# Expert stage: token-row gathers moved to a four-slot ring and issued six blocks ahead, with SBUF re-laid out to make room

A Trainium2 kernel in raw Bass, reviewed for correctness before it was run.

## The reference

~~~python
import jax, jax.numpy as jnp
from jax import lax
import numpy as np
D_MODEL = 1024
BATCH = 1
SEQ = 1024
DEPTH = 1
DEC_BATCH = 8
DEC_SEQ = 1
PAST_LEN = 8192
PAGE_SIZE = 128
HGRN_HEADS = 4
HGRN_DK = 128
HGRN_DV = 128
HGRN_KEY_WIDTH = HGRN_HEADS * HGRN_DK
HGRN_VAL_WIDTH = HGRN_HEADS * HGRN_DV
CHUNK = 32
CONV_WIDTH = 512
CONV_K = 3
IN_WIDTH = 2 * HGRN_KEY_WIDTH + 2 * HGRN_VAL_WIDTH + 3 * CONV_WIDTH + 2 * D_MODEL
N_EXPERTS = 64
TOP_K = 8
N_GROUPS = 8
TOPK_GROUPS = 4
EXPERT_FF = 256
SHARED_FF = 256
ROUTED_SCALE = 2.5
MOE_BLOCK = 128
NORM_EPS = 1e-6
kernel_name = "hgrn2_shortconv_moe_adaln_decode_step"
def _split_points():
    sizes = (HGRN_KEY_WIDTH, HGRN_KEY_WIDTH, HGRN_VAL_WIDTH, HGRN_VAL_WIDTH,
             CONV_WIDTH, CONV_WIDTH, CONV_WIDTH, D_MODEL, D_MODEL)
    return list(np.cumsum(sizes)[:-1])
def rmsnorm(x, g):
    xf = x.astype(jnp.float32)
    y = xf * lax.rsqrt(jnp.mean(xf * xf, axis=-1, keepdims=True) + NORM_EPS)
    return (y * g.astype(jnp.float32)).astype(x.dtype)
def swiglu(x, w_gate, w_up, w_down):
    return (jax.nn.silu(x @ w_gate) * (x @ w_up)) @ w_down
def hgrn2_chunked(q, k, v, log_f, s0):
    B, T, H, _ = q.shape
    pad = (-T) % CHUNK
    n_chunks = (T + pad) // CHUNK
    def to_chunks(a):
        a = jnp.pad(a, ((0, 0), (0, pad), (0, 0), (0, 0)))
        return a.reshape(B, n_chunks, CHUNK, H, a.shape[-1]).transpose(1, 0, 3, 2, 4)
    q, k, v, log_f = (to_chunks(a) for a in (q, k, v, log_f))
    b = jnp.cumsum(log_f, axis=3)
    b_last = b[:, :, :, -1:, :]
    q_in = q * jnp.exp(b)
    k_in = k * jnp.exp(-b)
    k_end = k * jnp.exp(b_last - b)
    causal = jnp.tril(jnp.ones((CHUNK, CHUNK), dtype=bool))
    att = jnp.where(causal, jnp.einsum("nbhtd,nbhsd->nbhts", q_in, k_in), 0.0)
    o_intra = jnp.einsum("nbhts,nbhsv->nbhtv", att, v)
    def step(S, xs):
        q_c, k_c, v_c, decay = xs
        o_c = jnp.einsum("bhtd,bhdv->bhtv", q_c, S)
        S = decay[..., None] * S + jnp.einsum("bhsd,bhsv->bhdv", k_c, v_c)
        return S, o_c
    s_fin, o_inter = lax.scan(step, s0, (q_in, k_end, v, jnp.exp(b_last[:, :, :, 0, :])))
    o = (o_intra + o_inter).transpose(1, 0, 3, 2, 4).reshape(B, n_chunks * CHUNK, H, -1)[:, :T]
    return o, s_fin
def hgrn2_branch(q_raw, f_raw, i_raw, g_raw, s0, lb, head_g):
    B, T, _ = q_raw.shape
    split_heads = lambda a, d: a.astype(jnp.float32).reshape(B, T, HGRN_HEADS, d)
    lb_h = lb.reshape(HGRN_HEADS, HGRN_DK)
    f = lb_h + (1.0 - lb_h) * jax.nn.sigmoid(split_heads(f_raw, HGRN_DK))
    q = jax.nn.silu(split_heads(q_raw, HGRN_DK))
    o, s_new = hgrn2_chunked(q, 1.0 - f, split_heads(i_raw, HGRN_DV), jnp.log(f), s0.astype(jnp.float32))
    o = rmsnorm(o, head_g) * jax.nn.silu(split_heads(g_raw, HGRN_DV))
    return o.reshape(B, T, HGRN_VAL_WIDTH).astype(q_raw.dtype), s_new.astype(s0.dtype)
def short_conv_branch(b_gate, c_gate, v, buf0, w_conv, b_conv):
    u = c_gate * v
    buf = jnp.concatenate([buf0.astype(u.dtype), u], axis=1)
    T = u.shape[1]
    conv = sum((buf[:, j:j + T] * w_conv[j] for j in range(CONV_K)), b_conv)
    return b_gate * conv, buf[:, T:]
def route(h, w_router, router_bias):
    T = h.shape[0]
    scores = jax.nn.sigmoid((h @ w_router).astype(jnp.float32))
    sel = scores + router_bias.astype(jnp.float32)
    grp = sel.reshape(T, N_GROUPS, N_EXPERTS // N_GROUPS)
    grp_score = lax.top_k(grp, 2)[0].sum(-1)
    _, top_g = lax.top_k(grp_score, TOPK_GROUPS)
    gmask = jax.nn.one_hot(top_g, N_GROUPS, dtype=jnp.float32).sum(1)
    emask = jnp.repeat(gmask, N_EXPERTS // N_GROUPS, axis=1) > 0
    _, top_i = lax.top_k(jnp.where(emask, sel, -jnp.inf), TOP_K)
    w = jnp.take_along_axis(scores, top_i, axis=1)
    w = w / jnp.sum(w, axis=-1, keepdims=True) * ROUTED_SCALE
    return top_i, w.astype(h.dtype)
def routed_experts(h, top_i, top_w, w_gate, w_up, w_down):
    T, D = h.shape
    A = T * TOP_K
    n_blocks = (A + N_EXPERTS * (MOE_BLOCK - 1)) // MOE_BLOCK
    n_rows = n_blocks * MOE_BLOCK
    e_flat = top_i.reshape(A).astype(jnp.int32)
    tok_flat = jnp.repeat(jnp.arange(T, dtype=jnp.int32), TOP_K)
    w_flat = top_w.reshape(A)
    order = jnp.argsort(e_flat)
    e_sorted = e_flat[order]
    counts = jnp.bincount(e_flat, length=N_EXPERTS).astype(jnp.int32)
    padded = (counts + MOE_BLOCK - 1) // MOE_BLOCK * MOE_BLOCK
    pad_end = jnp.cumsum(padded)
    pad_start = pad_end - padded
    start = jnp.cumsum(counts) - counts
    dest = pad_start[e_sorted] + jnp.arange(A, dtype=jnp.int32) - start[e_sorted]
    row_tok = jnp.full((n_rows,), T, jnp.int32).at[dest].set(tok_flat[order])
    row_w = jnp.zeros((n_rows,), h.dtype).at[dest].set(w_flat[order])
    blk_exp = jnp.minimum(
        jnp.searchsorted(pad_end, jnp.arange(n_blocks, dtype=jnp.int32) * MOE_BLOCK, side="right"),
        N_EXPERTS - 1)
    h_pad = jnp.concatenate([h, jnp.zeros((1, D), h.dtype)], axis=0)
    def block(args):
        tok, e = args
        return swiglu(h_pad[tok], w_gate[e], w_up[e], w_down[e])
    out = lax.map(block, (row_tok.reshape(n_blocks, MOE_BLOCK), blk_exp))
    out = out.reshape(n_rows, D) * row_w[:, None]
    return jax.ops.segment_sum(out, row_tok, num_segments=T + 1)[:T]
def layer(x, c, s_hgrn, s_conv, lb, p):
    B, T, D = x.shape
    mod = jax.nn.silu(c) @ p["w_ada"] + p["b_ada"]
    sh1, sc1, g1, sh2, sc2, g2 = [m[:, None, :] for m in jnp.split(mod, 6, axis=-1)]
    h = rmsnorm(x, p["norm_mix_g"]) * (1.0 + sc1) + sh1
    proj = h @ p["w_in"]
    qa, fa, ia, ga, bb, cc, vb, mga, mgb = jnp.split(proj, _split_points(), axis=-1)
    ya, s_hgrn_new = hgrn2_branch(qa, fa, ia, ga, s_hgrn, lb, p["hgrn_norm_g"])
    yb, s_conv_new = short_conv_branch(bb, cc, vb, s_conv, p["conv_w"], p["conv_b"])
    mixed = (jax.nn.sigmoid(mga) * (ya @ p["w_out_hgrn"])
             + jax.nn.sigmoid(mgb) * (yb @ p["w_out_conv"]))
    x = x + g1 * (mixed @ p["w_o"])
    h2 = (rmsnorm(x, p["norm_ffn_g"]) * (1.0 + sc2) + sh2).reshape(B * T, D)
    top_i, top_w = route(h2, p["w_router"], p["router_bias"])
    ffn = (routed_experts(h2, top_i, top_w, p["w_exp_gate"], p["w_exp_up"], p["w_exp_down"])
           + swiglu(h2, p["w_sh_gate"], p["w_sh_up"], p["w_sh_down"]))
    x = x + g2 * ffn.reshape(B, T, D)
    return x, s_hgrn_new, s_conv_new
def setup_inputs(seed: int = 0) -> dict:
    key = jax.random.key(seed)
    ks = jax.random.split(key, 32)
    nrm = lambda k, shape, scale: jax.random.normal(k, shape, jnp.float32) * scale
    D = D_MODEL
    return {
        "x_prompt": nrm(ks[0], (BATCH, SEQ, D), 1.0),
        "x_sample": nrm(ks[1], (DEC_BATCH, DEC_SEQ, D), 1.0),
        "state_hgrn": nrm(ks[2], (DEPTH, DEC_BATCH, HGRN_HEADS, HGRN_DK, HGRN_DV), 0.3),
        "state_conv": nrm(ks[3], (DEPTH, DEC_BATCH, CONV_K - 1, CONV_WIDTH), 1.0),
        "c_prompt": nrm(ks[4], (BATCH, D), 1.0),
        "c_sample": nrm(ks[5], (DEC_BATCH, D), 1.0),
        "w_ada": nrm(ks[6], (DEPTH, D, 6 * D), 0.5 * D ** -0.5),
        "b_ada": nrm(ks[7], (DEPTH, 6 * D), 0.02),
        "norm_mix_g": 1.0 + nrm(ks[8], (DEPTH, D), 0.02),
        "norm_ffn_g": 1.0 + nrm(ks[9], (DEPTH, D), 0.02),
        "w_in": nrm(ks[10], (DEPTH, D, IN_WIDTH), D ** -0.5),
        "lb_logits": nrm(ks[11], (DEPTH + 1, HGRN_KEY_WIDTH), 0.3),
        "hgrn_norm_g": 1.0 + nrm(ks[12], (DEPTH, HGRN_HEADS, HGRN_DV), 0.02),
        "conv_w": nrm(ks[13], (DEPTH, CONV_K, CONV_WIDTH), CONV_K ** -0.5),
        "conv_b": nrm(ks[14], (DEPTH, CONV_WIDTH), 0.02),
        "w_out_hgrn": nrm(ks[15], (DEPTH, HGRN_VAL_WIDTH, D), HGRN_VAL_WIDTH ** -0.5),
        "w_out_conv": nrm(ks[16], (DEPTH, CONV_WIDTH, D), CONV_WIDTH ** -0.5),
        "w_o": nrm(ks[17], (DEPTH, D, D), D ** -0.5),
        "w_router": nrm(ks[18], (DEPTH, D, N_EXPERTS), D ** -0.5),
        "router_bias": nrm(ks[19], (DEPTH, N_EXPERTS), 0.01),
        "w_exp_gate": nrm(ks[20], (DEPTH, N_EXPERTS, D, EXPERT_FF), D ** -0.5),
        "w_exp_up": nrm(ks[21], (DEPTH, N_EXPERTS, D, EXPERT_FF), D ** -0.5),
        "w_exp_down": nrm(ks[22], (DEPTH, N_EXPERTS, EXPERT_FF, D), EXPERT_FF ** -0.5),
        "w_sh_gate": nrm(ks[23], (DEPTH, D, SHARED_FF), D ** -0.5),
        "w_sh_up": nrm(ks[24], (DEPTH, D, SHARED_FF), D ** -0.5),
        "w_sh_down": nrm(ks[25], (DEPTH, SHARED_FF, D), SHARED_FF ** -0.5),
        "final_norm_g": 1.0 + nrm(ks[26], (D,), 0.02),
    }
def reference(x_prompt, x_sample, state_hgrn, state_conv, c_prompt, c_sample,
              w_ada, b_ada, norm_mix_g, norm_ffn_g, w_in, lb_logits, hgrn_norm_g,
              conv_w, conv_b, w_out_hgrn, w_out_conv, w_o, w_router, router_bias,
              w_exp_gate, w_exp_up, w_exp_down, w_sh_gate, w_sh_up, w_sh_down, final_norm_g):
    lb_all = jnp.cumsum(jax.nn.softmax(lb_logits.astype(jnp.float32), axis=0), axis=0)
    bp = x_prompt.shape[0]
    xp, xs = x_prompt, x_sample
    zero_h = jnp.zeros((bp, HGRN_HEADS, HGRN_DK, HGRN_DV), x_prompt.dtype)
    zero_c = jnp.zeros((bp, CONV_K - 1, CONV_WIDTH), x_prompt.dtype)
    hp_list, cp_list, hs_list, cs_list = [], [], [], []
    for l in range(DEPTH):
        p = {
            "w_ada": w_ada[l], "b_ada": b_ada[l], "norm_mix_g": norm_mix_g[l], "norm_ffn_g": norm_ffn_g[l],
            "w_in": w_in[l], "hgrn_norm_g": hgrn_norm_g[l], "conv_w": conv_w[l], "conv_b": conv_b[l],
            "w_out_hgrn": w_out_hgrn[l], "w_out_conv": w_out_conv[l], "w_o": w_o[l],
            "w_router": w_router[l], "router_bias": router_bias[l],
            "w_exp_gate": w_exp_gate[l], "w_exp_up": w_exp_up[l], "w_exp_down": w_exp_down[l],
            "w_sh_gate": w_sh_gate[l], "w_sh_up": w_sh_up[l], "w_sh_down": w_sh_down[l],
        }
        xp, hp, cp = layer(xp, c_prompt, zero_h, zero_c, lb_all[l], p)
        xs, hs, cs = layer(xs, c_sample, state_hgrn[l], state_conv[l], lb_all[l], p)
        hp_list.append(hp)
        cp_list.append(cp)
        hs_list.append(hs)
        cs_list.append(cs)
    y_prompt = rmsnorm(xp, final_norm_g)
    y_sample = rmsnorm(xs, final_norm_g)
    return (y_prompt, y_sample, jnp.stack(hp_list), jnp.stack(cp_list), jnp.stack(hs_list), jnp.stack(cs_list))
_drawn_inputs = setup_inputs
def setup_inputs(seed=0):
    import zlib
    import numpy as np
    out = dict(_drawn_inputs(seed))
    spreads = {}
    factors = {'hgrn_norm_g': 6.661, 'conv_b': 5.257, 'final_norm_g': 2.766}
    for name, (base, spread) in spreads.items():
        noise = np.random.default_rng([zlib.crc32(name.encode()), seed]).standard_normal(out[name].shape)
        drawn = base * np.exp(spread * noise) if base else spread * noise
        out[name] = __import__('jax').numpy.asarray(drawn.astype(out[name].dtype))
    for name, factor in factors.items():
        out[name] = (out[name] * factor).astype(out[name].dtype)
    return out
~~~

## The kernel before

This version passed the check below.

Parts that the change does not touch are left out, as marked.

~~~python
from contextlib import ExitStack
import numpy as np
import concourse.bass as bass
from concourse import mybir
ALU = mybir.AluOpType
ACT = mybir.ActivationFunctionType
AX = mybir.AxisListType
F32 = mybir.dt.float32
F32R = mybir.dt.float32r
BF16 = mybir.dt.bfloat16
F16 = mybir.dt.float16
I32 = mybir.dt.int32
U32 = mybir.dt.uint32
P = 128
D = 1024
KD = D // P
T = 1024
NS = 8
TT = T + NS
TILES = T // P + 1
PIECE = TT // 3
PIECES = TT // PIECE
H = 4
HK = 128
W = 512
CH = W // P
CHUNK = 32
CPG = P // CHUNK
GROUPS = T // P
E = 64
EG = 8
FF = 256
TOPK, TOPG = 8, 4
SCALE = 2.5
EPS = 1e-6
ROW0 = 1
ROWS = ROW0 + TT + P
XW = D + E
ITEMS = 2 * E
CROWS = 32
NADA = 6 * D // 512
FIRST = 4
SPAN = 8
AHEAD = 4
RING = 4
NEG = -1e30
WHOLE = 12582912.0
def rows_of(t):
    return P if t < TILES - 1 else NS
class Steps:
    def __init__(self, eng, sem):
        self.eng, self.sem, self.n, self.shift = eng, sem, 0, 0
    def run(self, ins):
# ... lines 54 to 67 left out
def layer(nc, a, o):
    with ExitStack() as top:
        stage = top.enter_context(ExitStack())
        held = []
        def sem(name):
            held.append(stage.enter_context(nc.semaphore(name)))
            return held[-1]
        def next_stage():
            with nc.Block() as block:
# ... lines 77 to 82 left out
        def sb(name, shape, dt=F32, ctx=top, side=None):
            return ctx.enter_context(nc.sbuf_tensor(name, shape, dt, side=side))
        banks = [top.enter_context(nc.psum_tensor(f"bank{i}", [P, 512], F32)) for i in range(8)]
        mod_d = nc.dram_tensor("mod_d", [NS + 1, 6 * D], F32).ap()
        gates_d = nc.dram_tensor("gates_d", [2 * KD, P, TT], F32).ap()
        x2_d = nc.dram_tensor("x2_d", [TT, D], F32).ap()
        xe_d = nc.dram_tensor("xe_d", [ROWS, XW], F32).ap()
        acc_d = nc.dram_tensor("acc_d", [ROWS, D], F32).ap()
        ident = sb("ident", [P, P])
        eps = sb("eps", [P, 1])
        NPAR = KD + 2 * CH + H + 3 * CH + CH
        par = sb("par", [P, NPAR])
        cT = sb("cT", [P, KD, CROWS])
        trunk = top.enter_context(ExitStack())
        at = -(-nc.sbuf_base // 32) * 32
        hT = sb("hT", [P, KD, TT], ctx=trunk)
        hT_hi = nc.alloc_sbuf_tensor_at("hT_hi", [P, KD, TT], F32R, offset=at)
        assert nc.sbuf_base == at + KD * TT * 4
        x_p = a["x_prompt"].rearrange("b t d -> (b t) d")
        x_s = a["x_sample"].rearrange("b t d -> (b t) d")
        def x_rows(t):
            return x_p[t * P:(t + 1) * P, :] if t < TILES - 1 else x_s
        w_in = a["w_in"].rearrange("l (k p) n -> p (l k) n", p=P)
        split = top.enter_context(ExitStack())
        hT_lo = sb("hT_lo", [P, KD, TT], F32R, split, "right")
        ada_v = a["w_ada"].rearrange("l (k p) n -> p (l k) n", p=P)
        b_ada_v = a["b_ada"].rearrange("l (n j c) -> l j n c", j=4, c=P)
        mod_v = mod_d.rearrange("r (n j c) -> r j n c", j=4, c=P)
        def condition(pe, bank, w):
            for k in range(KD):
                for j in range(4):
                    last = pe.matmul(bank[j * CROWS:(j + 1) * CROWS, 0:P], cT[:, k, :], w[:, k, j * P:(j + 1) * P],
                                     start=(k == 0), stop=(k == KD - 1))
            return last
        with ExitStack() as c1:
            par_rows = sb("par_rows", [NPAR, P], ctx=c1)
            c_rows = sb("c_rows", [NS + 1, D], ctx=c1)
            wada = sb("wada", [P, FIRST, KD, 512], ctx=c1)
# ... lines 121 to 137 left out
            O_G, O_LB, O_HG, O_CW, O_CB = 0, KD, KD + 2 * CH, KD + 2 * CH + H, KD + 2 * CH + H + 3 * CH
            with nc.Block() as block:
                @block.sync
                def _(sp):
# ... lines 142 to 146 left out
                    for j in range(4):
                        sp.dma_start(badd[j * CROWS:j * CROWS + NS + 1, :, :],
                                     b_ada_v[:, j, 0:FIRST, :].to_broadcast([NS + 1, FIRST, P])).then_inc(b_in, 16)
                    for at, src in ((O_G, a["norm_mix_g"].rearrange("l (k p) -> (l k) p", p=P)),
                                    (O_LB, a["lb_logits"].rearrange("l (k p) -> (l k) p", p=P)),
# ... lines 152 to 158 left out
                def _(pool):
                    pool.memset(badd[:], 0.0).then_inc(zero_ok, 1)
                    pool.memset(cT[:], 0.0).then_inc(zero_ok, 1)
                    pool.memset(ident[:], 0.0).then_inc(pool1, 1)
                    pool.wait_ge(pool1, 1)
# ... lines 164 to 201 left out
                def _(pe):
# ... lines 203 to 216 left out
                    pe.wait_ge(par_in, 16 * 5)
                    pe.transpose(banks[6][:, 256:256 + NPAR], par_rows[:], ident[0:NPAR, 0:NPAR]).then_inc(par_T, 1)
                    cond(2)
                    cond(3)
# ... lines 221 to 241 left out
                def _(dve):
# ... lines 243 to 255 left out
                    for n in range(FIRST):
                        dve.wait_ge(mod_ps, n + 1)
                        dve.tensor_tensor(mod[:, n, :], banks[n % 2][:, 0:P], badd[:, n, :], ALU.add).then_inc(mod_ok, 1)
                        if n == 1:
                            dve.wait_ge(par_T, 1)
                            dve.tensor_copy(par[:], banks[6][:, 256:256 + NPAR]).then_inc(par_T, 1)
                    dve.wait_ge(modT_ps, 1)
                    dve.wait_ge(par_T, 2)
# ... lines 264 to 289 left out
        with ExitStack() as c2:
# ... lines 291 to 293 left out
            with ExitStack() as c3:
# ... lines 295 to 301 left out
                next_stage()
                token_mixers(nc, a, o, sb, sem, banks, par, ident, eps, w_in, gates_d, hT, qT, fT, gT, bT, cvT, vv,
                             (O_LB, O_HG, O_CW, O_CB))
            mix = top.enter_context(ExitStack())
            mT_lo = sb("mT_lo", [P, KD, TT], F32R, mix, "right")
            wo_raw = sb("wo_raw", [P, 2, 2, D], F32, mix, "right")
            wo_in = [top.enter_context(nc.semaphore(f"wo_in{c}")) for c in range(2)]
            next_stage()
            merge(nc, a, sb, sem, banks, gates_d, qT, bT, hT_hi, mT_lo, wo_raw, wo_in, condition, ada_v, b_ada_v, mod_v)
        next_stage()
        output_and_norm(nc, a, sb, sem, banks, ident, eps, mod_d, x2_d, xe_d, x_rows, hT_hi, mT_lo, wo_raw, wo_in, hT)
        mix.close()
        with ExitStack() as c5:
            def far(name, shape, dt=F32):
                return sb(name, shape, dt, c5, "right")
            wdn = far("wexp_down", [P, RING, FF // P, D])
            wexp = far("wexp", [P, RING, 2, KD * FF])
            table = far("table", [1, ITEMS + AHEAD, 2], I32)
            starts = far("starts", [1, E], I32)
            total = far("total", [1, 1], I32)
            lists = far("lists", [P, ITEMS + AHEAD], U32)
            ix = [far(f"ix{b}", [P, 1], U32) for b in range(2)]
            xg = nc.alloc_sbuf_tensor_at("xg", [P, 2, XW], F32, offset=at)
            next_stage()
            up_in = [top.enter_context(nc.semaphore(f"up_in{i}")) for i in range(RING)]
            down_in = top.enter_context(nc.semaphore("down_in"))
            gat = [top.enter_context(nc.semaphore(f"gat{b}")) for b in range(2)]
            routing(nc, a, sb, sem, banks, ident, hT, xe_d, acc_d, table, starts, total, lists, ix, xg, gat, wexp, wdn,
                    up_in, down_in)
            trunk.close()
            next_stage()
            experts(nc, a, sb, sem, banks, ident, xe_d, acc_d, table, starts, total, lists, ix, xg, gat, wexp, wdn, up_in,
                    down_in)
        next_stage()
        final(nc, a, o, sb, sem, eps, mod_d, x2_d, acc_d)
def project_in(nc, a, ctx, sb, sem, banks, w_in, hT, hT_hi, hT_lo, qT, fT, gT, bT, cvT, vv):
    raw = sb("w_raw", [P, KD, P], ctx=ctx)
# ... lines 339 to 343 left out
    PER = CH * PIECES
    VPER = 2 * TILES
    NB = 6
    PASSES = 7
    with nc.Block() as block:
        @block.sync
        def _(sp):
            sp.dma_start(raw[:], w_in[:, :, 0:P]).then_inc(raw_in, 16)
            with sp.Fori(1, PASSES * CH) as u:
                sp.wait_ge(w_ready, u)
                sp.dma_start(raw[:], w_in[:, :, bass.ds(u * P, P)]).then_inc(raw_in, 16)
        @block.gpsimd
        def _(pool):
# ... lines 357 to 433 left out
def token_mixers(nc, a, o, sb, sem, banks, par, ident, eps, w_in, gates_d, hT, qT, fT, gT, bT, cvT, vv, offsets):
    O_LB, O_HG, O_CW, O_CB = offsets
    GA = 7 * W
    with ExitStack() as ctx:
# ... lines 438 to 451 left out
        def load_gate(sp, tile, j):
            sp.dma_start(wg[j][:], w_in[:, :, bass.ds(tile * P + GA, P)]).then_inc(wg_in[j], 16)
        def take_gate(act, tile, n):
            act.wait_ge(gate_ps, tile * PIECES + n + 1)
# ... lines 456 to 486 left out
        S = tile("S", [P, CPG + 1, W])
# ... lines 488 to 495 left out
        PAIRS = GROUPS // 2
# ... lines 497 to 500 left out
        def slot(b, j):
            return (CPG * b + j) % (2 * CPG) if j in (0, CPG) else j
        def groups(eng, prepare, finish, enter=None, leave=None):
            prepare(0, 0)
            with eng.Fori(0, PAIRS - 1) as i:
# ... lines 506 to 513 left out
        with nc.Block() as block:
# ... lines 515 to 537 left out
            def _(act):
# ... lines 539 to 541 left out
                act.wait_ge(const_ok, 5)
                def prepare(g, b, between=None):
                    act.activation(h3(lnf[:]), grp(fT, g), ACT.Ln).then_inc(ln_ok, 1)
                    act.wait_ge(cum_ok, g + 1)
# ... lines 546 to 550 left out
                    act.activation(exe[:], rest[:], ACT.Exp).then_inc(exe_ok, 1)
                def finish(g, b, ahead):
                    for j in range(CPG):
                        rows = slice(j * CHUNK, (j + 1) * CHUNK)
# ... lines 555 to 567 left out
            def _(dve):
# ... lines 569 to 585 left out
                def prepare(g, b):
# ... lines 587 to 603 left out
                    dve.wait_ge(kend_ok, g + 1)
                def finish(g, b, ahead):
                    dve.wait_ge(att_ps, g + 1)
                    dve.sem_inc(passed, 1)
# ... lines 608 to 624 left out
            def _(pe):
                for ahead_by_one in (am_ok, kR_ok, S_ok, o_ok, o_ps):
                    pe.sem_inc(ahead_by_one, 1)
                def prepare(g, b):
# ... lines 629 to 633 left out
                    last.then_inc(att_ps, 1)
                def finish(g, b, ahead):
                    pe.wait_ge(kend_ok, g + 1)
                    pe.wait_ge(kR_ok, g + 1)
# ... lines 638 to 850 left out
def merge(nc, a, sb, sem, banks, gates_d, yaT, ybT, m_hi, m_lo, wo_raw, wo_in, condition, ada_v, b_ada_v, mod_v):
    with ExitStack() as ctx:
# ... lines 853 to 858 left out
        REST = NADA - FIRST
# ... lines 860 to 866 left out
        with nc.Block() as block:
            @block.sync
            def _(sp):
                def load(t, j):
                    for x in range(2):
                        sp.dma_start(wo[j][:, x], out_w[x][:, :, bass.ds(t * P, P)]).then_inc(w_ok[j], 16)
                        sp.dma_start(gate[j][:, x, :], gates_d[bass.ds(t + x * KD, 1)].rearrange(
                            "a p t -> p (a t)")).then_inc(w_ok[j], 16)
                def load_ada(n, j):
                    sp.dma_start(wada[j][:], ada_v[:, :, bass.ds(n * 512 + FIRST * 512, 512)]).then_inc(ada_in[j], 16)
                for j in range(2):
                    load(j, j)
# ... lines 879 to 881 left out
                for j in range(4):
                    sp.dma_start(badd[j * CROWS:j * CROWS + NS + 1, :, :],
                                 b_ada_v[:, j, FIRST:, :].to_broadcast([NS + 1, REST, P])).then_inc(b_in, 16)
                with sp.Fori(1, KD // 2) as i:
                    for j in range(2):
# ... lines 887 to 893 left out
                for j in range(4):
                    sp.dma_start(mod_v[:, j, FIRST:, :], mod[j * CROWS:j * CROWS + NS + 1, :, :]).then_inc(mod_out, 16)
                sp.wait_ge(mod_out, 64)
            @block.gpsimd
# ... lines 898 to 934 left out
            def _(dve):
# ... lines 936 to 945 left out
                with dve.Fori(0, KD // 2) as i:
# ... lines 947 to 967 left out
                    rest(i, 2 * PIECES - 1)
def output_and_norm(nc, a, sb, sem, banks, ident, eps, mod_d, x2_d, xe_d, x_rows, m_hi, m_lo, wo_raw, wo_in, h2T):
    with ExitStack() as ctx:
        def tile(name, shape, dt=F32):
# ... lines 972 to 988 left out
        with nc.Block() as block:
            @block.sync
            def _(sp):
                for j, m in enumerate((2, 4, 3)):
                    sp.dma_start(cond[:, j, :], mod_d[NS:NS + 1, m * D:(m + 1) * D].to_broadcast([P, D])).then_inc(cond_in, 16)
                    sp.dma_start(cond_s[:, j, :], mod_d[0:NS, m * D:(m + 1) * D]).then_inc(cond_in, 16)
                sp.dma_start(gff[:], a["norm_ffn_g"].to_broadcast([P, D])).then_inc(cond_in, 16)
                for c in range(2, KD // 2):
                    sp.wait_ge(wlo_ok, 2 * c - 2)
                    load_out(sp, a, wo_raw, wo_in, c)
                for t in range(TILES):
# ... lines 1000 to 1002 left out
                    sp.wait_ge(h2_ok, t + 1)
                    sp.dma_start(xe_d[ROW0 + t * P:ROW0 + t * P + r, 0:D], h2[0:r, t % 2, :]).then_inc(stored[t % 2], 16)
                for b in range(2):
                    sp.wait_ge(stored[b], 32 * ((TILES + 1 - b) // 2))
# ... lines 1007 to 1013 left out
            def _(pe):
                def product(t):
# ... lines 1016 to 1026 left out
                    last.then_inc(mm, 1)
                def turn(t):
                    r = rows_of(t)
                    pe.wait_ge(h2_ok, t + 1)
# ... lines 1031 to 1096 left out
def routing(nc, a, sb, sem, banks, ident, hT, xe_d, acc_d, table, starts, total, lists, ix, xg, gat, wexp, wdn, up_in,
            down_in):
    with ExitStack() as ctx:
# ... lines 1100 to 1151 left out
        FULL = TILES - 1
        with nc.Block() as block:
            @block.sync
            def _(sp):
                sp.dma_start(wr[:], a["w_router"].rearrange("l (p k) n -> p (l k) n", p=P)).then_inc(w_ok, 16)
                sp.dma_start(rb[:], a["router_bias"].to_broadcast([P, E])).then_inc(rb_ok, 16)
                sp.dma_start(wsh[:, :, 0:FF], a["w_sh_gate"].rearrange("l (p k) n -> p (l k) n", p=P)).then_inc(sh_in, 16)
                sp.dma_start(wsh[:, :, FF:], a["w_sh_up"].rearrange("l (p k) n -> p (l k) n", p=P)).then_inc(sh_in, 16)
# ... lines 1160 to 1166 left out
                for c in range(2):
                    sp.dma_start(xe_d[0:ROW0, c * (XW // 2):(c + 1) * (XW // 2)], zero[0:ROW0, :]).then_inc(stored[2], 16)
                    sp.dma_start(acc_d[0:ROW0, c * (D // 2):(c + 1) * (D // 2)], zero[0:ROW0, 0:D // 2]).then_inc(stored[2], 16)
                    sp.dma_start(xe_d[ROW0 + TT:, c * (XW // 2):(c + 1) * (XW // 2)], zero[:]).then_inc(stored[2], 16)
                sp.wait_ge(wt_ok, 1)
                for t in range(TILES):
                    r = rows_of(t)
                    sp.dma_start(xe_d[ROW0 + t * P:ROW0 + t * P + r, D:], wts[0:r, t, :]).then_inc(stored[2], 16)
                for t in range(TILES):
                    r = rows_of(t)
                    sp.wait_ge(y_ok, 2 * t + 2)
                    sp.dma_start(acc_d[ROW0 + t * P:ROW0 + t * P + r, :], ysh[0:r, t % 2, :]).then_inc(stored[t % 2], 16)
                sp.wait_ge(stored[2], 16 * (TILES + 6))
                for b in range(2):
                    sp.wait_ge(stored[b], 16 * ((TILES + 1 - b) // 2))
            @block.gpsimd
            def _(pool):
# ... lines 1184 to 1190 left out
                pool.iota(iota[:], [[1, ITEMS + AHEAD]], base=0, channel_multiplier=0,
                          allow_small_or_imprecise_dtypes=True).then_inc(const_ok, 1)
                pool.iota(idle[:], [[0, 1]], base=ROW0 + TT, channel_multiplier=1,
                          allow_small_or_imprecise_dtypes=True).then_inc(const_ok, 1)
                pool.iota(tokp[:], [[P, TILES]], base=ROW0, channel_multiplier=1,
                          allow_small_or_imprecise_dtypes=True).then_inc(const_ok, 1)
                pool.iota(ramp[:], [[1, P]], base=0, channel_multiplier=0,
# ... lines 1198 to 1203 left out
                pool.affine_select(out=trii[:], in_=trii[:], compare_op=ALU.is_ge, fill=0.0, base=0,
                                   pattern=[[1, P]], channel_multiplier=-1).then_inc(const_ok, 1)
                pool.affine_select(out=lower[:], in_=lower[:], compare_op=ALU.is_gt, fill=0.0, base=0,
                                   pattern=[[1, EG], [-1, EG]], channel_multiplier=0).then_inc(const_ok, 1)
                for r, (f, n) in enumerate(pieces):
                    pool.wait_ge(g_ok, 2 * r + 2)
                    at = hs[:, f, n * PIECE:(n + 1) * PIECE]
                    pool.tensor_tensor(at, at, sg[:, r % 2, :], ALU.mult).then_inc(h_ok, 1)
                pool.wait_ge(stored[2], 16 * (TILES + 6))
                for b in range(2):
                    pool.wait_ge(ix_ok, b + 1)
                    pool.indirect_dma_start(out=xg[:, b, 0:XW], out_offset=None, in_=xe_d,
                                            in_offset=bass.IndirectOffsetOnAxis(ap=ix[b][:, 0:1], axis=0)).then_inc(gat[b], 16)
            CONST = 11
            @block.tensor
            def _(pe):
                pe.wait_ge(w_ok, 16)
                for n in range(PIECES):
                    for k in range(KD):
# ... lines 1223 to 1230 left out
                last.then_inc(sc_ps, 1)
                def shared_up(r, f, n, amid=None):
                    toks = slice(n * PIECE, (n + 1) * PIECE)
                    if r >= 1:
# ... lines 1235 to 1328 left out
            def _(dve):
# ... lines 1330 to 1401 left out
                s.link(dve.tensor_copy(nb[:, 2:3], banks[6][0:E, 0:1]))
                dve.tensor_scalar(past[:], iota[0:E, 0:ITEMS + AHEAD], nb[:, 2:3], None, ALU.is_ge).then_inc(past_ok, 1)
                s.run(dve.tensor_copy(starts[:], banks[6][0:1, P:P + E]))
                def places(t):
# ... lines 1406 to 1408 left out
                    dve.tensor_tensor(hot[0:r, t % 2].rearrange("p j k n -> p (j k) n"),
                                      ramp[0:r, :].unsqueeze(1).to_broadcast([r, 2 * TOPK, P]),
                                      place[0:r, t].rearrange("p j k -> p (j k)").unsqueeze(2).to_broadcast([r, 2 * TOPK, P]),
                                      ALU.is_equal).then_inc(hot_ok, 1)
                for t in range(0, 2):
                    places(t)
                dve.wait_ge(tab_ps, 1)
                n = ITEMS + AHEAD
                s.run(dve.tensor_copy(table[:, :, 0], banks[7][0:1, 0:n]))
                s.run(dve.tensor_scalar(table[:, :, 1], banks[7][0:1, 0:n], float(E - 1), None, ALU.min))
                s.run(dve.tensor_copy(total[:], banks[7][0:1, 500:501]))
                s.run(dve.tensor_copy(lists[:, ITEMS:], idle[:].to_broadcast([P, AHEAD])))
                for t in range(2, TILES):
                    places(t)
                dve.wait_ge(ids_ps, TILES)
                s.link(dve.tensor_copy(ids[:, 0, :], banks[1][:, 0:P]))
                s.link(dve.tensor_scalar(ids[:, 1, :], ids[:, 0, :], 0.0, idle[:, 0:1], ALU.is_equal, ALU.mult))
                s.link(dve.tensor_tensor(lists[:, 0:ITEMS], ids[:, 0, :], ids[:, 1, :], ALU.add))
                for b in range(2):
                    dve.tensor_copy(ix[b][:], lists[:, b:b + 1]).then_inc(ix_ok, 1)
def load_up(eng, a, wexp, e, slot, landed):
    for x, name in enumerate(("w_exp_gate", "w_exp_up")):
        eng.dma_start(wexp[:, slot, x, :], a[name][0, bass.ds(e, 1)].rearrange("e (p k) n -> p (e k n)", p=P)).then_inc(landed, 16)
def load_down(eng, a, wdn, e, slot, landed):
    eng.dma_start(wdn[:, slot].rearrange("p f n -> p (f n)"),
                  a["w_exp_down"][0, bass.ds(e, 1)].rearrange("e (p f) n -> p (e f n)", p=P)).then_inc(landed, 16)
def experts(nc, a, sb, sem, banks, ident, xe_d, acc_d, table, starts, total, lists, ix, xg, gat, wexp, wdn, up_in, down_in):
    with ExitStack() as ctx:
        def tile(name, shape, dt=F32):
            return sb(name, shape, dt, ctx)
        tile("xg_room", [P, 2, XW])
        x_hi = tile("x_hi", [P, 2, KD, P], F32R)
        x_lo = tile("x_lo", [P, 2, KD, P], F32R)
        w_hi = tile("wexp_hi", [P, 2, 2, KD * FF], F32R)
        w_lo = tile("wexp_lo", [P, 2, 2, KD * FF], F32R)
        sg = tile("sg", [P, FF])
        hh = tile("hh", [P, FF])
        hT = tile("hTe", [P, FF // P, P])
        ob = tile("ob", [P, 2, D])
        wcol = tile("wcol", [P, RING])
        none = tile("none", [P, D // 2])
        ixs = [tile(f"ixs{b}", [P, 1], U32) for b in range(2)]
        names = "ix ixs tp xhi xlo wc whi wlo gu sg h hp hT dn ob scat wu wd pad".split()
        (ix_ok, ixs_ok, x_tp, xhi_ok, xlo_ok, wc_ok, whi_ok, wlo_ok, gu_ps, sg_ok, h_ok, h_tp, hT_ok, dn_ps, ob_ok, added,
         up_ok, _, pad_ok) = (sem("s6" + n) for n in names)
        passed = sem("s6passed")
        def entry(eng, i, field, top):
            return eng.value_load(table[0:1, bass.ds(i, 1), field:field + 1].rearrange("a b c -> a (b c)"),
                                  min_val=0, max_val=top)
        def blocks(eng, body):
            with eng.Fori(0, ITEMS // SPAN) as span:
                with eng.If(entry(eng, span * SPAN, 0, E) < E):
                    with eng.Fori(0, SPAN // RING) as part:
                        for q in range(RING):
                            i = span * SPAN + part * RING + q
                            with eng.If(entry(eng, i, 0, E) < E):
                                body(i, q)
                            eng.nop()
                    eng.nop()
                eng.nop()
        def gathered(i, q, ahead):
            return (i - q) * 8 + 16 * ((q + ahead) // 2 + 1)
        with nc.Block() as block:
            @block.sync
            def _(sp):
                def blocks_to(e):
                    return sp.value_load(starts[0:1, bass.ds(e, 1)], min_val=1, max_val=ITEMS)
                def landed_up(slot, round_):
                    sp.wait_ge(up_in[slot], 32 * round_ + 32)
                    sp.sem_inc(up_ok, 1)
                def next_up(e, slot):
# ... lines 1480 to 1487 left out
                landed_up(1, 0)
                for e in range(2, RING):
                    load_up(sp, a, wexp, e, e, up_in[e])
                    sp.wait_ge(down_in, 16 * e)
                    load_down(sp, a, wdn, e, e, down_in)
                for e in range(2, RING):
                    landed_up(e, 0)
                for j in range(RING):
                    next_up(RING + j, j)
                    if j:
                        landed_up(j - 1, 1)
                next_down(RING, 0)
                with sp.Fori(2, E // RING) as r:
                    for j in range(RING):
                        next_up(r * RING + j, j)
                        landed_up((j - 1) % RING, r if j else r - 1)
                        next_down(r * RING + j - 3, (j + 1) % RING)
                landed_up(RING - 1, E // RING - 1)
                for j in range(1, RING):
                    next_down(E - RING + j, j)
                sp.wait_ge(down_in, 16 * E)
            @block.gpsimd
            def _(pool):
                pool.memset(none[:], 0.0).then_inc(pad_ok, 1)
                pool.wait_ge(pad_ok, 1)
                for c in range(2):
                    pool.dma_start(acc_d[ROW0 + TT:, c * (D // 2):(c + 1) * (D // 2)], none[:]).then_inc(added, 16)
                def gather(j, b):
                    pool.wait_ge(ix_ok, j - 1)
                    pool.sem_inc(passed, 1)
                    pool.indirect_dma_start(out=xg[:, b, 0:XW], out_offset=None, in_=xe_d,
                                            in_offset=bass.IndirectOffsetOnAxis(ap=ix[b][:, 0:1], axis=0)).then_inc(gat[b], 16)
                for j in range(2, 4):
                    pool.wait_ge(x_tp, j - 1)
                    pool.wait_ge(wc_ok, j - 1)
                    gather(j, j % 2)
                def block_of(i, q):
                    b = q % 2
                    pool.wait_ge(x_tp, i + 3)
                    pool.wait_ge(wc_ok, i + 3)
                    gather(i + 4, b)
                    pool.wait_ge(ob_ok, 2 * i + 4)
                    pool.wait_ge(ixs_ok, i + 1)
                    pool.wait_ge(added, 16 * i + 32)
                    pool.sem_inc(passed, 1)
                    pool.indirect_dma_start(out=acc_d, out_offset=bass.IndirectOffsetOnAxis(ap=ixs[b][:, 0:1], axis=0),
                                            in_=ob[:, b, :], in_offset=None, compute_op=ALU.add).then_inc(added, 16)
                blocks(pool, block_of)
                n = pool.value_load(total[0:1, 0:1], min_val=E, max_val=ITEMS)
                pool.wait_ge(added, 16 * n + 32)
                for b in range(2):
                    pool.wait_ge(gat[b], 16 * ((n + 5 - b) // 2))
            @block.tensor
            def _(pe):
                def turn(j, b, here):
                    pe.wait_ge(gat[b], here)
                    if j is not 0:
                        pe.wait_ge(xlo_ok, 2 * j)
                    for k in range(KD):
                        last = pe.transpose(banks[1 + k // 4][:, (k % 4) * P:(k % 4 + 1) * P], xg[:, b, k * P:(k + 1) * P],
                                            ident[:])
                    last.then_inc(x_tp, 1)
                def up(j, b):
                    pe.wait_ge(xlo_ok, 2 * j + 2)
                    pe.wait_ge(wlo_ok, 2 * j + 2)
                    for k in range(KD):
                        for n, (stat, mov) in enumerate(((x_hi, w_hi), (x_hi, w_lo), (x_lo, w_hi))):
                            last = pe.matmul(banks[0][:].rearrange("p (g n) -> p g n", g=2), stat[:, b, k, :],
                                             mov[:, b, :, k * FF:(k + 1) * FF], start=(k == 0 and n == 0),
                                             stop=(k == KD - 1 and n == 2))
                    last.then_inc(gu_ps, 1)
                pe.sem_inc(ob_ok, 2)
                turn(0, 0, 16)
                turn(1, 1, 16)
                up(0, 0)
                def block_of(i, q):
                    b = q % 2
                    e = entry(pe, i, 1, E - 1)
                    pe.wait_ge(h_ok, i + 1)
                    for f in range(FF // P):
                        last = pe.transpose(banks[3][:, f * P:(f + 1) * P], hh[:].rearrange("p (n f) -> p f n", f=FF // P)[:, f, :], ident[:])
                    last.then_inc(h_tp, 1)
                    turn(i + 2, b, gathered(i, q, 2))
                    up(i + 1, 1 - b)
                    slot = e & (RING - 1)
                    pe.wait_ge(hT_ok, i + 1)
                    pe.wait_ge(ob_ok, 2 * i + 2)
                    pe.wait_ge(down_in, e * 16 + 16)
                    for half in range(2):
                        for f in range(FF // P):
                            last = pe.matmul(banks[4 + half][:], hT[:, f, :],
                                             wdn[:, bass.ds(slot, 1), f, half * 512:half * 512 + 512].rearrange("p a n -> p (a n)"),
                                             start=(f == 0), stop=(f == FF // P - 1))
                    last.then_inc(dn_ps, 1)
                blocks(pe, block_of)
            @block.scalar
            def _(act):
                def take(j, b):
                    act.wait_ge(x_tp, j + 1)
                    for half in range(2):
                        act.activation(x_hi[:, b, 4 * half:4 * half + 4, :].rearrange("p k n -> p (k n)"),
# ... lines 1589 to 1605 left out
                def block_of(i, q):
# ... lines 1607 to 1612 left out
                    act.wait_ge(dn_ps, i + 1)
                    act.wait_ge(wc_ok, i + 1)
                    act.wait_ge(ixs_ok, i + 1)
                    for half in range(2):
                        act.activation(ob[:, b, 512 * half:512 * half + 512], banks[4 + half][:], ACT.Copy,
                                       scale=wcol[:, q:q + 1]).then_inc(ob_ok, 1)
                blocks(act, block_of)
            @block.vector
            def _(dve):
                def take(j, b):
                    for half in range(2):
                        at = slice(4 * half, 4 * half + 4)
                        dve.wait_ge(xhi_ok, 2 * j + half + 1)
                        dve.tensor_tensor(x_lo[:, b, at, :].rearrange("p k n -> p (k n)"), banks[1 + half][:],
                                          x_hi[:, b, at, :].rearrange("p k n -> p (k n)"), ALU.subtract).then_inc(xlo_ok, 1)
                def weight(e, q, here):
                    dve.wait_ge(gat[q % 2], here)
                    dve.sem_inc(passed, 1)
                    dve.tensor_copy(wcol[:, q:q + 1], xg[:, q % 2, bass.ds(e + D, 1)]).then_inc(wc_ok, 1)
                def rest_of_weights(e, j, b):
                    for g in range(2):
                        dve.wait_ge(whi_ok, 2 * j + g + 1)
                        dve.tensor_tensor(w_lo[:, b, g, :],
                                          wexp[:, bass.ds(e & (RING - 1), 1), g, :].rearrange("p a n -> p (a n)"),
                                          w_hi[:, b, g, :], ALU.subtract).then_inc(wlo_ok, 1)
                def gate(j):
                    dve.wait_ge(sg_ok, j + 1)
                    dve.tensor_tensor(hh[:], sg[:], banks[0][:, FF:], ALU.mult).then_inc(h_ok, 1)
                def to_gather(j, b):
                    dve.tensor_copy(ix[b][:], lists[:, bass.ds(j, 1)]).then_inc(ix_ok, 1)
                def to_add(j, b):
                    dve.tensor_copy(ixs[b][:], lists[:, bass.ds(j, 1)]).then_inc(ixs_ok, 1)
                e = entry(dve, 0, 1, E - 1)
                weight(e, 0, 16)
                take(0, 0)
                to_gather(2, 0)
                rest_of_weights(e, 0, 0)
                e = entry(dve, 1, 1, E - 1)
                weight(e, 1, 16)
                take(1, 1)
                to_gather(3, 1)
                rest_of_weights(e, 1, 1)
                gate(0)
                e = entry(dve, 2, 1, E - 1)
                weight(e, 2, 32)
                rest_of_weights(e, 2, 0)
                def block_of(i, q):
                    b = q % 2
                    take(i + 2, b)
                    to_gather(i + 4, b)
                    gate(i + 1)
                    dve.wait_ge(added, 16 * i + 16)
                    dve.sem_inc(passed, 1)
                    to_add(i, b)
                    e = entry(dve, i + 3, 1, E - 1)
                    weight(e, (q + 3) % RING, gathered(i, q, 3))
                    rest_of_weights(e, i + 3, 1 - b)
                blocks(dve, block_of)
def final(nc, a, o, sb, sem, eps, mod_d, x2_d, acc_d):
    with ExitStack() as ctx:
        def tile(name, shape, dt=F32):
            return sb(name, shape, dt, ctx)
        g2 = tile("g2", [P, D])
        g2s = tile("g2s", [NS, D])
# ... lines 1677 to 1691 left out
        with nc.Block() as block:
            @block.sync
            def _(sp):
                for t in range(TILES):
                    r = rows_of(t)
                    sp.dma_start(aa[0:r, t, :], acc_d[ROW0 + t * P:ROW0 + t * P + r, :]).then_inc(a_in[t], 16)
                for t in range(TILES):
                    sp.wait_ge(y_ok, t + 1)
# ... lines 1700 to 1704 left out
            def _(act):
                act.dma_start(g2[:], mod_d[NS:NS + 1, 5 * D:].to_broadcast([P, D])).then_inc(c_in, 16)
                act.dma_start(g2s[:], mod_d[0:NS, 5 * D:]).then_inc(c_in, 16)
                for t in range(TILES):
# ... lines 1709 to 1746 left out
_INS = ["x_prompt", "x_sample", "state_hgrn", "state_conv", "c_prompt", "c_sample", "w_ada", "b_ada", "norm_mix_g",
# ... lines 1748 to 1750 left out
_OUTS = [("y_prompt", (1, T, D)), ("y_sample", (NS, 1, D)), ("hgrn_prompt", (1, 1, H, HK, HK)),
         ("conv_prompt", (1, 1, 2, W)), ("hgrn_sample", (1, NS, H, HK, HK)), ("conv_sample", (1, NS, 2, W))]
def kernel(**inputs):
# ... lines 1754 to 1757 left out
    for name in _INS:
        arrays["in_" + name] = np.ascontiguousarray(inputs[name])
        a[name] = nc.dram_tensor("in_" + name, arrays["in_" + name].shape, F32, kind="ExternalInput").ap()
    for name, shape in _OUTS:
        o[name] = nc.dram_tensor("out_" + name, shape, F32, kind="ExternalOutput").ap()
# ... lines 1763 to 1766 left out
~~~

## The change

The change lets the expert loop gather token rows further ahead of use. `xg`, `ix` and `gat` go from two slots to `RING` = 4, routing issues the first four gathers instead of two, and the loop gathers block `i + AHEAD` with `AHEAD` = 6. To pay for the larger `xg`, `par` and `cT` move into `trunk` so that they are freed before the expert stage. The zero tile `none` is halved and broadcast by the DMA that clears the idle rows of `acc_d`.

~~~diff
--- before.py
+++ after.py
@@ -40,9 +40,9 @@
 CROWS = 32
 NADA = 6 * D // 512
 FIRST = 4
 SPAN = 8
-AHEAD = 4
+AHEAD = 6
 RING = 4
 NEG = -1e30
 WHOLE = 12582912.0
 def rows_of(t):
@@ -89,16 +89,16 @@
         xe_d = nc.dram_tensor("xe_d", [ROWS, XW], F32).ap()
         acc_d = nc.dram_tensor("acc_d", [ROWS, D], F32).ap()
         ident = sb("ident", [P, P])
         eps = sb("eps", [P, 1])
-        NPAR = KD + 2 * CH + H + 3 * CH + CH
-        par = sb("par", [P, NPAR])
-        cT = sb("cT", [P, KD, CROWS])
         trunk = top.enter_context(ExitStack())
         at = -(-nc.sbuf_base // 32) * 32
         hT = sb("hT", [P, KD, TT], ctx=trunk)
         hT_hi = nc.alloc_sbuf_tensor_at("hT_hi", [P, KD, TT], F32R, offset=at)
         assert nc.sbuf_base == at + KD * TT * 4
+        NPAR = KD + 2 * CH + H + 3 * CH + CH
+        par = sb("par", [P, NPAR], ctx=trunk)
+        cT = sb("cT", [P, KD, CROWS], ctx=trunk)
         x_p = a["x_prompt"].rearrange("b t d -> (b t) d")
         x_s = a["x_sample"].rearrange("b t d -> (b t) d")
         def x_rows(t):
             return x_p[t * P:(t + 1) * P, :] if t < TILES - 1 else x_s
@@ -319,14 +319,14 @@
             table = far("table", [1, ITEMS + AHEAD, 2], I32)
             starts = far("starts", [1, E], I32)
             total = far("total", [1, 1], I32)
             lists = far("lists", [P, ITEMS + AHEAD], U32)
-            ix = [far(f"ix{b}", [P, 1], U32) for b in range(2)]
-            xg = nc.alloc_sbuf_tensor_at("xg", [P, 2, XW], F32, offset=at)
+            ix = [far(f"ix{b}", [P, 1], U32) for b in range(RING)]
+            xg = nc.alloc_sbuf_tensor_at("xg", [P, RING, XW], F32, offset=at)
             next_stage()
             up_in = [top.enter_context(nc.semaphore(f"up_in{i}")) for i in range(RING)]
             down_in = top.enter_context(nc.semaphore("down_in"))
-            gat = [top.enter_context(nc.semaphore(f"gat{b}")) for b in range(2)]
+            gat = [top.enter_context(nc.semaphore(f"gat{b}")) for b in range(RING)]
             routing(nc, a, sb, sem, banks, ident, hT, xe_d, acc_d, table, starts, total, lists, ix, xg, gat, wexp, wdn,
                     up_in, down_in)
             trunk.close()
             next_stage()
@@ -1209,9 +1209,9 @@
                     pool.wait_ge(g_ok, 2 * r + 2)
                     at = hs[:, f, n * PIECE:(n + 1) * PIECE]
                     pool.tensor_tensor(at, at, sg[:, r % 2, :], ALU.mult).then_inc(h_ok, 1)
                 pool.wait_ge(stored[2], 16 * (TILES + 6))
-                for b in range(2):
+                for b in range(RING):
                     pool.wait_ge(ix_ok, b + 1)
                     pool.indirect_dma_start(out=xg[:, b, 0:XW], out_offset=None, in_=xe_d,
                                             in_offset=bass.IndirectOffsetOnAxis(ap=ix[b][:, 0:1], axis=0)).then_inc(gat[b], 16)
             CONST = 11
@@ -1423,9 +1423,9 @@
                 dve.wait_ge(ids_ps, TILES)
                 s.link(dve.tensor_copy(ids[:, 0, :], banks[1][:, 0:P]))
                 s.link(dve.tensor_scalar(ids[:, 1, :], ids[:, 0, :], 0.0, idle[:, 0:1], ALU.is_equal, ALU.mult))
                 s.link(dve.tensor_tensor(lists[:, 0:ITEMS], ids[:, 0, :], ids[:, 1, :], ALU.add))
-                for b in range(2):
+                for b in range(RING):
                     dve.tensor_copy(ix[b][:], lists[:, b:b + 1]).then_inc(ix_ok, 1)
 def load_up(eng, a, wexp, e, slot, landed):
     for x, name in enumerate(("w_exp_gate", "w_exp_up")):
         eng.dma_start(wexp[:, slot, x, :], a[name][0, bass.ds(e, 1)].rearrange("e (p k) n -> p (e k n)", p=P)).then_inc(landed, 16)
@@ -1435,9 +1435,9 @@
 def experts(nc, a, sb, sem, banks, ident, xe_d, acc_d, table, starts, total, lists, ix, xg, gat, wexp, wdn, up_in, down_in):
     with ExitStack() as ctx:
         def tile(name, shape, dt=F32):
             return sb(name, shape, dt, ctx)
-        tile("xg_room", [P, 2, XW])
+        tile("xg_room", [P, RING, XW])
         x_hi = tile("x_hi", [P, 2, KD, P], F32R)
         x_lo = tile("x_lo", [P, 2, KD, P], F32R)
         w_hi = tile("wexp_hi", [P, 2, 2, KD * FF], F32R)
         w_lo = tile("wexp_lo", [P, 2, 2, KD * FF], F32R)
@@ -1445,9 +1445,9 @@
         hh = tile("hh", [P, FF])
         hT = tile("hTe", [P, FF // P, P])
         ob = tile("ob", [P, 2, D])
         wcol = tile("wcol", [P, RING])
-        none = tile("none", [P, D // 2])
+        none = tile("none", [P, D // 4])
         ixs = [tile(f"ixs{b}", [P, 1], U32) for b in range(2)]
         names = "ix ixs tp xhi xlo wc whi wlo gu sg h hp hT dn ob scat wu wd pad".split()
         (ix_ok, ixs_ok, x_tp, xhi_ok, xlo_ok, wc_ok, whi_ok, wlo_ok, gu_ps, sg_ok, h_ok, h_tp, hT_ok, dn_ps, ob_ok, added,
          up_ok, _, pad_ok) = (sem("s6" + n) for n in names)
@@ -1466,9 +1466,9 @@
                             eng.nop()
                     eng.nop()
                 eng.nop()
         def gathered(i, q, ahead):
-            return (i - q) * 8 + 16 * ((q + ahead) // 2 + 1)
+            return (i - q) * 4 + 16 * ((q + ahead) // RING + 1)
         with nc.Block() as block:
             @block.sync
             def _(sp):
                 def blocks_to(e):
@@ -1510,23 +1510,24 @@
             def _(pool):
                 pool.memset(none[:], 0.0).then_inc(pad_ok, 1)
                 pool.wait_ge(pad_ok, 1)
                 for c in range(2):
-                    pool.dma_start(acc_d[ROW0 + TT:, c * (D // 2):(c + 1) * (D // 2)], none[:]).then_inc(added, 16)
-                def gather(j, b):
-                    pool.wait_ge(ix_ok, j - 1)
+                    pool.dma_start(acc_d[ROW0 + TT:, c * (D // 2):(c + 1) * (D // 2)].rearrange("t (j n) -> t j n", j=2),
+                                   none[:].unsqueeze(1).to_broadcast([P, 2, D // 4])).then_inc(added, 16)
+                def gather(j, q):
+                    pool.wait_ge(ix_ok, j - (RING - 1))
                     pool.sem_inc(passed, 1)
-                    pool.indirect_dma_start(out=xg[:, b, 0:XW], out_offset=None, in_=xe_d,
-                                            in_offset=bass.IndirectOffsetOnAxis(ap=ix[b][:, 0:1], axis=0)).then_inc(gat[b], 16)
-                for j in range(2, 4):
-                    pool.wait_ge(x_tp, j - 1)
-                    pool.wait_ge(wc_ok, j - 1)
-                    gather(j, j % 2)
+                    pool.indirect_dma_start(out=xg[:, q, 0:XW], out_offset=None, in_=xe_d,
+                                            in_offset=bass.IndirectOffsetOnAxis(ap=ix[q][:, 0:1], axis=0)).then_inc(gat[q], 16)
+                for j in range(RING, AHEAD):
+                    pool.wait_ge(x_tp, j - (RING - 1))
+                    pool.wait_ge(wc_ok, j - (RING - 1))
+                    gather(j, j % RING)
                 def block_of(i, q):
                     b = q % 2
                     pool.wait_ge(x_tp, i + 3)
                     pool.wait_ge(wc_ok, i + 3)
-                    gather(i + 4, b)
+                    gather(i + AHEAD, (q + AHEAD) % RING)
                     pool.wait_ge(ob_ok, 2 * i + 4)
                     pool.wait_ge(ixs_ok, i + 1)
                     pool.wait_ge(added, 16 * i + 32)
                     pool.sem_inc(passed, 1)
@@ -1534,18 +1535,18 @@
                                             in_=ob[:, b, :], in_offset=None, compute_op=ALU.add).then_inc(added, 16)
                 blocks(pool, block_of)
                 n = pool.value_load(total[0:1, 0:1], min_val=E, max_val=ITEMS)
                 pool.wait_ge(added, 16 * n + 32)
-                for b in range(2):
-                    pool.wait_ge(gat[b], 16 * ((n + 5 - b) // 2))
+                for q in range(RING):
+                    pool.wait_ge(gat[q], 16 * ((n + AHEAD + RING - 1 - q) // RING))
             @block.tensor
             def _(pe):
-                def turn(j, b, here):
-                    pe.wait_ge(gat[b], here)
+                def turn(j, q, here):
+                    pe.wait_ge(gat[q], here)
                     if j is not 0:
                         pe.wait_ge(xlo_ok, 2 * j)
                     for k in range(KD):
-                        last = pe.transpose(banks[1 + k // 4][:, (k % 4) * P:(k % 4 + 1) * P], xg[:, b, k * P:(k + 1) * P],
+                        last = pe.transpose(banks[1 + k // 4][:, (k % 4) * P:(k % 4 + 1) * P], xg[:, q, k * P:(k + 1) * P],
                                             ident[:])
                     last.then_inc(x_tp, 1)
                 def up(j, b):
                     pe.wait_ge(xlo_ok, 2 * j + 2)
@@ -1566,9 +1567,9 @@
                     pe.wait_ge(h_ok, i + 1)
                     for f in range(FF // P):
                         last = pe.transpose(banks[3][:, f * P:(f + 1) * P], hh[:].rearrange("p (n f) -> p f n", f=FF // P)[:, f, :], ident[:])
                     last.then_inc(h_tp, 1)
-                    turn(i + 2, b, gathered(i, q, 2))
+                    turn(i + 2, (q + 2) % RING, gathered(i, q, 2))
                     up(i + 1, 1 - b)
                     slot = e & (RING - 1)
                     pe.wait_ge(hT_ok, i + 1)
                     pe.wait_ge(ob_ok, 2 * i + 2)
@@ -1625,11 +1626,11 @@
                         dve.wait_ge(xhi_ok, 2 * j + half + 1)
                         dve.tensor_tensor(x_lo[:, b, at, :].rearrange("p k n -> p (k n)"), banks[1 + half][:],
                                           x_hi[:, b, at, :].rearrange("p k n -> p (k n)"), ALU.subtract).then_inc(xlo_ok, 1)
                 def weight(e, q, here):
-                    dve.wait_ge(gat[q % 2], here)
+                    dve.wait_ge(gat[q], here)
                     dve.sem_inc(passed, 1)
-                    dve.tensor_copy(wcol[:, q:q + 1], xg[:, q % 2, bass.ds(e + D, 1)]).then_inc(wc_ok, 1)
+                    dve.tensor_copy(wcol[:, q:q + 1], xg[:, q, bass.ds(e + D, 1)]).then_inc(wc_ok, 1)
                 def rest_of_weights(e, j, b):
                     for g in range(2):
                         dve.wait_ge(whi_ok, 2 * j + g + 1)
                         dve.tensor_tensor(w_lo[:, b, g, :],
@@ -1637,30 +1638,30 @@
                                           w_hi[:, b, g, :], ALU.subtract).then_inc(wlo_ok, 1)
                 def gate(j):
                     dve.wait_ge(sg_ok, j + 1)
                     dve.tensor_tensor(hh[:], sg[:], banks[0][:, FF:], ALU.mult).then_inc(h_ok, 1)
-                def to_gather(j, b):
-                    dve.tensor_copy(ix[b][:], lists[:, bass.ds(j, 1)]).then_inc(ix_ok, 1)
+                def to_gather(j, q):
+                    dve.tensor_copy(ix[q][:], lists[:, bass.ds(j, 1)]).then_inc(ix_ok, 1)
                 def to_add(j, b):
                     dve.tensor_copy(ixs[b][:], lists[:, bass.ds(j, 1)]).then_inc(ixs_ok, 1)
                 e = entry(dve, 0, 1, E - 1)
                 weight(e, 0, 16)
                 take(0, 0)
-                to_gather(2, 0)
+                to_gather(4, 0)
                 rest_of_weights(e, 0, 0)
                 e = entry(dve, 1, 1, E - 1)
                 weight(e, 1, 16)
                 take(1, 1)
-                to_gather(3, 1)
+                to_gather(5, 1)
                 rest_of_weights(e, 1, 1)
                 gate(0)
                 e = entry(dve, 2, 1, E - 1)
-                weight(e, 2, 32)
+                weight(e, 2, 16)
                 rest_of_weights(e, 2, 0)
                 def block_of(i, q):
                     b = q % 2
                     take(i + 2, b)
-                    to_gather(i + 4, b)
+                    to_gather(i + AHEAD, (q + AHEAD) % RING)
                     gate(i + 1)
                     dve.wait_ge(added, 16 * i + 16)
                     dve.sem_inc(passed, 1)
                     to_add(i, b)
~~~

## The check

The check is the build for the chip, then a run in the instruction-level simulator with its race detector on. The run must end, and the outputs must be finite and agree with the reference within bounds. The ways it can end:

A. it passes
B. a data race: two accesses to the same memory (SBUF, PSUM or DRAM) that nothing orders, a PSUM bank conflict among them
C. a semaphore race: a wait that different increments can meet, or an increment or clear that is not ordered with a wait and can change what the wait sees
D. deadlock or hang: instructions wait on each other for ever, whether the build finds the cycle, the simulator stops, or the run times out
E. NaN or inf turns up in an output or on the way
F. wrong values: finite, but they differ from the reference by more than the check allows
G. a read of memory that was never written or still holds another tile's data, or an access out of bounds
H. the build refuses the kernel: no space, an operand or instruction that the hardware rules do not allow, or a check of the builder such as low-precision accumulation
I. the chip stops the program with an error

## The review, before the run

**Slots of `xg`.** Gather j writes slot j % 4, so block j−4 must have been transposed and its weight column read.
- Before the loop, j = 4 and 5 wait `x_tp` and `wc_ok` ≥ j−3, which is exactly that.
- In the loop, `gather(i + AHEAD, (q + AHEAD) % RING)` fills slot (i+2) % 4. Its old occupant is i+2, and `pool.wait_ge(x_tp, i + 3)` and `pool.wait_ge(wc_ok, i + 3)` cover both readers.

**Counts on `gat`.** Gather j is number j//4 + 1 on its semaphore.
- `gathered` gives (i−q)·4 + 16·((q+ahead)//4 + 1). For i = 1, ahead = 3 this is slot 0 and 32, matching j = 4. For i = 2, ahead = 2 it is again slot 0 and 32.
- `weight(e, 2, 16)` is right because gather 2 is now the first on `gat[2]`.
- Gather j+4 cannot start until both waiters on gather j have passed, so no wait can be met by a later increment.
- The final drain covers n+6 gathers. Slot q gets (n+9−q)//4 of them, which is the formula written.

**`ix` slots.** `to_gather(4, 0)` and `to_gather(5, 1)` follow the waits on `gat[0]` and `gat[1]`. In block i, DVE overwrites the `ix` of gather i+2, whose landing it already awaited in `weight` for i+2. The expert `ix_ok` reaches j−3 for gather j, the value awaited. In routing, four copies meet the waits 1 to 4.

**Deadlock.** Gather 4 needs turn 0, weight 0 and `to_gather(4, 0)`. Gather 5 needs the next of each. None depends on a pool block. Turn 2 and weights 2 and 3 use gathers already issued by routing. No cycle appears.

**Overlap with `hT`.** `xg` is 4·1088·4 = 17408 bytes, now over k = 0 to 4 of `hT` (33024 bytes). Routing gathers only after the pool has passed `pool.wait_ge(g_ok, 2 * r + 2)` for every piece. Each piece's matmuls contract over all k, so this closes the larger overlap as it did the smaller. After `trunk.close()`, `xg_room` has the same size and starts where `hT` did.

**Lifetime of `par` and `cT`.** Their visible users are the early stages, `token_mixers` and `condition` in `merge`, all before `trunk.close()`. With 32-byte alignment, `hT` starts at the rounded base and the assert still holds. The end of the three tensors is unchanged.

**Space, the least trusted place.** Expert-stage bytes per partition:
- Left: ident and eps 544, `xg_room` 17408, `x_hi`/`x_lo` 16384, `w_hi`/`w_lo` 65536, `sg`/`hh`/`hTe` 3072, `ob` 8192, `wcol` 32, `none` 1024, `ixs` 64. Total 112256.
- Right: `wdn` 32768, `wexp` 65536, table 1088, starts 256, total 32, lists 544, `ix` 128. Total 100352.

The sum is 212608. The Trainium skill's SBUF page leaves about 208 KiB after the descriptor scratch. It fits with about 200 bytes to spare, and would not without both savings. Routing grows by about 96 bytes on the right. Its full tile list is not shown, so a small risk remains.

**Bounds.** `lists` and `table` have 134 entries. The largest list index is 127+6 = 133, and the largest table index is 130. The tail of `lists` is filled with `idle` over `AHEAD` columns, and those `xe_d` rows are zeroed. The table's 134 PSUM columns stay clear of column 500.

**Zeroing `acc_d`.** Each of two DMAs writes [128, 2, 256] from a stride-0 source. The destination names each element once; the skill's DMA page allows a repeated source. `added` still starts at 32.

**Unchanged paths.** `wcol` reuse is ordered by DVE's `sg_ok` wait, assuming the hidden ACT body computes the next block's gate before its output. `ob` and `ixs` still rest on `added`. PSUM use, numerics and weight streaming are untouched.

Chances: A 88, B 3, C 1, D 2, E 0.5, F 1, G 1, H 3, I 0.5.

Forecast: A.

## The result

The version failed with a semaphore race.

~~~text
SemaphoreRace: DVE (I-7921) waits for semaphore $101 s6scat >= 16, which can be met by Pool (I-6402) (incremented it to 16) and also by Pool (I-6403) (incremented it to 32): on hardware the wait may pass after either.
~~~

## The repair

A later version passed the same check. Against the failing version:

~~~diff
--- before.py
+++ after.py
@@ -1638,18 +1638,19 @@
                                           w_hi[:, b, g, :], ALU.subtract).then_inc(wlo_ok, 1)
                 def gate(j):
                     dve.wait_ge(sg_ok, j + 1)
                     dve.tensor_tensor(hh[:], sg[:], banks[0][:, FF:], ALU.mult).then_inc(h_ok, 1)
                 def to_gather(j, q):
                     dve.tensor_copy(ix[q][:], lists[:, bass.ds(j, 1)]).then_inc(ix_ok, 1)
                 def to_add(j, b):
                     dve.tensor_copy(ixs[b][:], lists[:, bass.ds(j, 1)]).then_inc(ixs_ok, 1)
                 e = entry(dve, 0, 1, E - 1)
+                dve.wait_ge(added, 32)
                 weight(e, 0, 16)
                 take(0, 0)
                 to_gather(4, 0)
                 rest_of_weights(e, 0, 0)
                 e = entry(dve, 1, 1, E - 1)
                 weight(e, 1, 16)
                 take(1, 1)
                 to_gather(5, 1)
                 rest_of_weights(e, 1, 1)
~~~

## Why

**The wait and the two increments.** `s6scat` is the semaphore that the code calls `added`: "scat" is the sixteenth word of `names`, and `added` is the sixteenth target.

The DVE wait at 16 is `dve.wait_ge(added, 16 * i + 16)` with i = 0. That threshold occurs only in the first block.

The two Pool increments, to 16 and to 32, come from the loop of two `pool.dma_start(acc_d[ROW0 + TT:, ...` copies that zero the idle rows. Both end in `.then_inc(added, 16)`, and Pool waits for neither before it issues the next instruction. With two transfers in flight on one semaphore, a threshold of 16 does not say which one supplied the count.

**Why the earlier version passed.** The two zeroing DMAs shared `added` there too, and the DVE wait was the same line. What differed was what DVE had already awaited.

- Before: routing issued gathers 0 and 1. Gather 2 was issued by the expert-stage Pool stream, after both zeroing DMAs. DVE's prologue had `weight(e, 2, 32)`, a wait on `gat[0]` for 16 + 16, so gather 2 had to finish. DVE thus reached the wait on `added` behind a later DMA of the same Pool queue.
- After: routing issues gathers 0 to 3. `weight(e, 2, 16)` waits on `gat[2]`, which routing filled. `take(2, 0)` hangs on turn 2, which waits on the same gather. `gate(1)` hangs on PE and ACT work for blocks 0 and 1.

So, in the lines printed, nothing that DVE awaits before its first wait on `added` comes from the expert-stage Pool stream. DVE's first dependence on such a gather is on gather 4: in block 1, `weight` waits on `gat[0]` for `gathered(1, 1, 3)` = 0 + 16·(4 // 4 + 1) = 32. That is one block too late. The lost order had been a side effect of gather 2 being issued in the expert stage; no line stated it.

**The repair.** The single line `dve.wait_ge(added, 32)` in DVE's prologue removes the fault.

- Only the two zeroing DMAs can bring `added` to 32 at that point. Scatter 0 waits for `ixs_ok` ≥ 1, and DVE supplies that in block 0, after this wait. The count is therefore exact.
- When DVE reaches i = 0, both increments are already behind it, and the wait for 16 cannot be ambiguous.
- It cannot deadlock: the zeroing DMAs wait only for `pad_ok`, which Pool's own memset raises.

It restores a real order. The ambiguous wait guarded no data, however. It protects `ixs[b]`, and through ACT's wait on `ixs_ok` also `ob[:, b, :]`, from being overwritten while scatter i−2 still reads it, and at i = 0 there is no such scatter. For i ≥ 2 the threshold is 32 + 16·(i−1), and Pool chains its scatters with `pool.wait_ge(added, 16 * i + 32)`.

**What needed no repair.** The repair leaves the `gathered` formula, the four-slot `xg`, `ix` and `gat`, the moves of `par` and `cT`, and the halved `none` as they were, and that version passes.

**What the evidence does not settle.**
- By what rule the detector accepted gather 2's completion as proof that both zeroing DMAs were done. That is inferred from the passing earlier version.
- The zeroing DMAs also changed shape in the same edit. No run separates that from the lost gather wait, though the code shows only the latter as an ordering that went away.
- A separate semaphore for the zeroing DMAs, with the thresholds on `added` rewritten to match and Pool waiting for that semaphore before scatter 0, should also work (not run).

## On a chip

By the code, this wait would do no harm on a chip: at i = 0 it guards no earlier read of `ixs` or `ob`, and Pool itself waits for `added` ≥ 32 before scatter 0 touches `acc_d`. The ambiguity is real all the same: the Trainium skill's DMA page ("DMA: Bandwidth & Descriptors") says that two DMAs in flight on one semaphore can together fill a count before the first has fully landed. No chip run is shown.

## The review in hindsight

The review passed over the fault in two short lines: "`added` still starts at 32" and "`ob` and `ixs` still rest on `added`". Both hold for the data that the later waits protect, but neither asks whether DVE's first wait, whose text did not change, kept its ordering. `added` starts at 0 and is brought to 32 by two unordered DMAs, while DVE's first wait on it, in block 0, asks only for 16. Setting 16·0 + 16 beside two `.then_inc(added, 16)` shows two possible suppliers.

The deciding fact was already in the review. Under deadlock it says "Turn 2 and weights 2 and 3 use gathers already issued by routing", and draws from it only that no cycle arises. The same fact means that DVE no longer waits for any expert-stage Pool DMA before it reads `added`. The diff line that turns `weight(e, 2, 32)` into `weight(e, 2, 16)` was checked for its count, not for the order that the old wait had carried.

The counts on `gat` and `ix_ok`, the slot reuse and the space sum were sound, and the repaired version keeps all those lines. C received one chance in a hundred, although two DMAs sharing a semaphore with a threshold below their sum was visible in the code.

## What to carry to other kernels

When prefetch moves work into an earlier stage, list every wait that used to hang on that work and ask what else it ordered; a wait that the diff does not touch can lose its support. Where several DMAs in flight share a semaphore, a wait should ask for their full sum, with nothing else that is not ordered after them able to raise the count by then, or come after something that already does. Check the first trips of a loop in particular, where a threshold of the form 16·i + 16 can fall inside the start-up increments.
